# A change to a kernel

A Trainium2 kernel in Tile. Each change is traced through the code before it is run; then its result is given, and at the end why.

## The inputs

From the reference program:

~~~python
D_MODEL = 1024
BATCH = 1
SEQ = 512
DEPTH = 2
GRID_W = 64
CTX_LEN = 256
HEAD_DIM = 64
NA_HEADS = 8
NA_WIDTH = NA_HEADS * HEAD_DIM
WIN_R = 8
WIN_C = 16
GQA_Q_HEADS = 8
GQA_KV_HEADS = 2
GQA_GROUP = GQA_Q_HEADS // GQA_KV_HEADS
GQA_WIDTH = GQA_Q_HEADS * HEAD_DIM
GQA_KV_WIDTH = GQA_KV_HEADS * HEAD_DIM
Q_BLOCK = 128
ROPE_THETA = 10000.0
ROT_AXIS = HEAD_DIM // 2
EPS = 1e-6
SPLIT_SIZES = (NA_WIDTH, NA_WIDTH, GQA_KV_WIDTH, GQA_KV_WIDTH,
               NA_WIDTH, GQA_WIDTH, NA_WIDTH, GQA_WIDTH, D_MODEL, D_MODEL)
KV_COLS = 2 * NA_WIDTH + 2 * GQA_KV_WIDTH
IN_COLS = sum(SPLIT_SIZES)
kernel_name = "hybrid_na_gqa_prefix_dit"
_drawn_inputs = setup_inputs
def setup_inputs(seed: int = 0) -> dict:
    key = jax.random.key(seed)
    ks = jax.random.split(key, 16)
    f32 = jnp.float32
    nrm = lambda k, shape, s: jax.random.normal(k, shape, f32) * s
    return {
        "x": nrm(ks[0], (BATCH, SEQ, D_MODEL), 1.0),
        "c": nrm(ks[1], (BATCH, D_MODEL), 1.0),
        "ctx": nrm(ks[2], (BATCH, CTX_LEN, D_MODEL), 1.0),
        "c_ctx": nrm(ks[3], (D_MODEL,), 1.0),
        "w_ada": nrm(ks[4], (DEPTH, D_MODEL, 3 * D_MODEL), D_MODEL ** -0.5),
        "b_ada": nrm(ks[5], (DEPTH, 3 * D_MODEL), 0.02),
        "norm_g": 1.0 + nrm(ks[6], (DEPTH, D_MODEL), 0.05),
        "w_in": nrm(ks[7], (DEPTH, D_MODEL, IN_COLS), D_MODEL ** -0.5),
        "q_norm_a": 1.0 + nrm(ks[8], (DEPTH, HEAD_DIM), 0.05),
        "k_norm_a": 1.0 + nrm(ks[9], (DEPTH, HEAD_DIM), 0.05),
        "q_norm_b": 1.0 + nrm(ks[10], (DEPTH, HEAD_DIM), 0.05),
        "k_norm_b": 1.0 + nrm(ks[11], (DEPTH, HEAD_DIM), 0.05),
        "rpb": nrm(ks[12], (DEPTH, NA_HEADS, 2 * WIN_R - 1, 2 * WIN_C - 1), 0.1),
        "w_o_a": nrm(ks[13], (DEPTH, NA_WIDTH, D_MODEL), NA_WIDTH ** -0.5),
        "w_o_b": nrm(ks[14], (DEPTH, GQA_WIDTH, D_MODEL), GQA_WIDTH ** -0.5),
        "w_out": nrm(ks[15], (DEPTH, D_MODEL, D_MODEL), D_MODEL ** -0.5),
    }
def setup_inputs(seed=0):
    import zlib
    import numpy as np
    out = dict(_drawn_inputs(seed))
    spreads = {}
    factors = {'b_ada': 3.645,
     'norm_g': 3.98,
     'q_norm_a': 8.0,
     'k_norm_a': 8.0,
     'q_norm_b': 8.0,
     'k_norm_b': 8.0,
     'rpb': 8.0}
    for name, (base, spread) in spreads.items():
        noise = np.random.default_rng([zlib.crc32(name.encode()), seed]).standard_normal(out[name].shape)
        drawn = base * np.exp(spread * noise) if base else spread * noise
        out[name] = __import__('jax').numpy.asarray(drawn.astype(out[name].dtype))
    for name, factor in factors.items():
        out[name] = (out[name] * factor).astype(out[name].dtype)
    return out
~~~

## The kernel

This version passes the check below. Parts that the changes do not touch are left out, as marked.

~~~python
from contextlib import ExitStack
import concourse.bass as bass
import concourse.tile as tile
from concourse import mybir
from concourse._compat import with_exitstack
F32 = mybir.dt.float32
F32R = mybir.dt.float32r
BF16 = mybir.dt.bfloat16
AF = mybir.ActivationFunctionType
ALU = mybir.AluOpType
AX = mybir.AxisListType.X
DM = 1024
# ... lines 13 to 15 left out
HD = 64
GRID_W = 64
ROWS = 8
KT = DM // 128
EPS = 1e-6
NEG = -1.0e30
NP_NA = (7, 8)
STAGE_T = (1, 2)
NP_GQ = (10, 11)
NT_NA, NT_GQ = 2, 2
NA_POOL = (1, 3)
GQ_POOL = (1, 3)
# ... lines 28 to 36 stand in the diff
def R(ap):
    return ap.bitcast(F32R)
def F(ap):
    return ap.bitcast(F32)
@with_exitstack
def hybrid_kernel(es: ExitStack, tc, x, ctx, cvec, w_ada, w_ada0, small, gvec, w_in, w_o_a, w_o_b, w_out,
                  bias_int, bias_edge, rope, ident_d, out):
    nc = tc.nc
    V, S, G, T = nc.vector, nc.scalar, nc.gpsimd, nc.tensor
    cp = es.enter_context(tc.tile_pool(name="cp", bufs=1))
    bigp = es.enter_context(tc.tile_pool(name="bigp", bufs=9))
    wp = es.enter_context(tc.tile_pool(name="wp", bufs=8))
    sp = es.enter_context(tc.tile_pool(name="sp", bufs=3))
    ztp = es.enter_context(tc.tile_pool(name="ztp", bufs=2))
    drp = es.enter_context(tc.tile_pool(name="drp", bufs=1, space=bass.MemoryType.DRAM))
    uid = [0]
    def nm(s):
        uid[0] += 1
        return f"{s}_{uid[0]}"
    def big(name):
        return bigp.tile([128, 3072], F32, tag="big", name=nm(name))
    pm = {}
    def ps_pool(stack, kind, bufs, cols):
        pool = tc.tile_pool(name=nm("ps" + kind), bufs=bufs, space=bass.MemoryType.PSUM, reuse_waits="tile")
        pm[kind] = (stack.enter_context(pool), cols)
# ... lines 62 to 64 left out
    def open_ps(x=0, **kinds):
# ... lines 66 to 71 left out
        for kind, (bufs, cols) in kinds.items():
            ps_pool(pm["es"], kind, bufs, cols)
    def psw(n=512, kind="w"):
        if kind == "w":
            kind = "f" if pm["i"] % pm["n"] == 0 else "x"
            pm["i"] += 1
        pool, cols = pm[kind]
        return pool.tile([128, cols], F32, tag=kind, name=nm("ps" + kind))[:, :n]
    x0, ctx0 = x[0], ctx[0]
    o_lat = out[0].rearrange("(r c) d -> c r d", c=GRID_W)
    xs1 = drp.tile([NLAT, DM], F32, name="xs1")
    zs = drp.tile([128, 4, NTOK], F32, name="zs")
    gd = [drp.tile([16, 128], F32, name=f"gd{i}") for i in range(2)]
    cd = drp.tile([16, 128], F32, name="cd")
    gs = [drp.tile([128, 4, NTOK], F32, name=f"gs{c}") for c in range(4)]
    def x_src(t):
        if t < 4:
            return x0[128 * t:128 * t + 128, :]
        return ctx0[(t - 4) * 128:(t - 3) * 128, :]
    es_n = ExitStack()
    open_ps(x=5)
    ident = cp.tile([128, 128], F32, name="ident")
    st_es = ExitStack()
    stp = st_es.enter_context(tc.tile_pool(name="stp", bufs=1))
    crow = stp.tile([16, 128], F32, name="crow")
# ... lines 97 to 137 stand in the diff
        row = lambda a: a.unsqueeze(1).to_broadcast([128, 2, n])
# ... lines 139 to 174 stand in the diff
            cb[h] = pool.tile([128, 2, 512], F32, tag="cb", name=nm("cb"), bufs=1)
            for v in range(nv):
                src = cd[8 * v + 4 * h:8 * v + 4 * h + 4].rearrange("k p -> (k p)").unsqueeze(0)
                nc.sync.dma_start(cb[h][:, v, :], src.to_broadcast([128, 512]))
        def load_tile(h, i):
            cb["w"] = pool.tile([128, 512], F32, tag="rawb", name=nm("rawb"), bufs=2)
            nc.sync.dma_start(cb["w"], w_ada[l, h, i])
        def dot(h, i, v):
            if v == 0:
                load_tile(h, i)
            w = cb["w"]
            o = w if v == nv - 1 else pool.tile([128, 512], BF16, tag="junk", name=nm("junk"), bufs=1)
            behind(ON_DVE, lambda: V.tensor_tensor_reduce(o, w, cb[h][:, v, :], 1.0, 0.0, ALU.mult, ALU.add,
                                                          asum[:, i, h, v:v + 1]))
        res = []
        for h in halves:
            res += [lambda h=h: load(h)] + [lambda h=h, i=i, v=v: dot(h, i, v) for i in tiles for v in range(nv)]
        return res
    def ada_sum(a, b, nv):
        s = sp.tile([128, b - a, 2], F32, tag="as", name=nm("as"), bufs=1)
        V.tensor_tensor(s[:, :, 0:nv], asum[:, a:b, 0, 0:nv], asum[:, a:b, 1, 0:nv], ALU.add)
        return s
    def ada_mod(l):
        mod_finish(l, ada_sum(0, 16, 2).rearrange("p (a k) v -> p a k v", a=2), 0, 8)
    def ada_gate(l, nv):
        g = sp.tile([128, 2, 8], F32, tag="ag", name=nm("ag"), bufs=1)
        n = 8 * nv
        V.tensor_tensor(g[:, 0:nv], ada_sum(16, 24, nv)[:, :, 0:nv].rearrange("p k v -> p v k"),
                        gcol[:, 52 + 8 * l:60 + 8 * l].unsqueeze(1).to_broadcast([128, nv, 8]), ALU.add)
        V.tensor_scalar(g[:, 0:nv], g[:, 0:nv], 0.5, None, ALU.mult)
        nc.sync.dma_start(gd[l][0:n].rearrange("n p -> p n"), g[:, 0:nv].rearrange("p v k -> p (v k)"))
    def rstd(ss, n, eps_n, w):
        a = sp.tile([128, 8], F32, tag="rsa", name=nm("rsa"))
        G.tensor_scalar(a[:, :w], ss, eps_n, None, ALU.add)
        b = sp.tile([128, 8], F32, tag="rsb", name=nm("rsb"))
        G.tensor_tensor(b[:, :w], a[:, :w], ehalf[:, :w], ALU.pow)
        return b[:, :w]
    def make_hx(l, t, xt, hx, pool):
        full = pool.tile([128, 8, 128], F32, tag="full", name=nm("full"), bufs=2)
        ss = sp.tile([128, 1], F32, tag="ss1", name=nm("ss1"))
        S.activation(full.rearrange("p a b -> p (a b)"), xt, AF.Square, accum_out=ss)
        rs = rstd(ss, 1, DM * EPS, 1)
        y = pool.tile([128, DM], F32, tag="y", name=nm("y"), bufs=1)
        V.tensor_scalar(y, xt, rs, None, ALU.mult)
        v = 0 if t < 4 else 1
        full = pool.tile([128, 8, 128], F32, tag="full", name=nm("full"), bufs=2)
        for h in range(2):
            pt = psw(512, "t")
            for k in range(4):
                T.transpose(pt[:, 128 * k:128 * k + 128], y[:, 512 * h + 128 * k:512 * h + 128 * k + 128], ident)
            for k in range(4):
                kk = 4 * h + k
                S.activation(full[:, kk, :], pt[:, 128 * k:128 * k + 128], AF.Identity,
                             bias=modc[:, l, v, kk:kk + 1], scale=modc[:, l, v, 8 + kk:9 + kk])
            hi = hx[0][h].rearrange("p (k n) -> p k n", k=4)[:, :, 128 * t:128 * t + 128]
# ... lines 230 to 258 stand in the diff
        for k in range(k0, k0 + nk):
            raw = raw_tile()
            nc.sync.dma_start(raw[:, :n], src[128 * k:128 * k + 128, col0:col0 + n])
            hi = pool.tile([128, 512], F32R, tag="whi" + x, name=nm("whi"), bufs=bufs)
            S.copy(hi[:, :n], raw[:, :n])
            lo = pool.tile([128, 512], F32R, tag="wlo" + x, name=nm("wlo"), bufs=bufs)
            e = lo_eng(k)
            e.tensor_tensor(lo[:, :n], raw[:, :n], F(hi[:, :n]), ALU.subtract)
            res.append((hi, lo))
        return res
    def load_w2(src, col0, nk, lo_eng):
        res = []
        for i in range(nk // 2):
            raw = raw_tile()
            nc.sync.dma_start(raw.rearrange("p (k n) -> p k n", k=2),
                              src[256 * i:256 * i + 256, col0:col0 + 256].rearrange("(k p) n -> p k n", k=2))
            hi = wp.tile([128, 512], F32R, tag="whi", name=nm("whi"), bufs=8)
            S.copy(hi, raw)
            lo = wp.tile([128, 512], F32R, tag="wlo", name=nm("wlo"), bufs=8)
            lo_eng(i).tensor_tensor(lo, raw, F(hi), ALU.subtract)
            res += [(hi[:, c:c + 256], lo[:, c:c + 256]) for c in (0, 256)]
        return res
    pool_lo = lambda k: G
    bq_lo = lambda k: G if k % 4 == 0 else V
    mix_lo = lambda k: V if k % 2 == 1 else G
    def hx_k(hx, part, k):
        return hx[part][k // 4].rearrange("p (k n) -> p k n", k=4)[:, k % 4, :]
    def mm3(ps, lhs, rhs, first, last):
        T.matmul(ps, lhs[0], rhs[0], start=first, stop=False)
        T.matmul(ps, lhs[0], rhs[1], start=False, stop=False)
        T.matmul(ps, lhs[1], rhs[0], start=False, stop=last)
    def tok_mm(ps, w, n, a, t, k0, k1):
        for k in range(k0, k1):
            hi, lo = a(0, k), a(1, k)
            mm3(ps, (R(hi[:, 128 * t:128 * t + 128]), R(lo[:, 128 * t:128 * t + 128])),
                (w[k][0][:, :n], w[k][1][:, :n]), k == 0, k == KT - 1)
    def tok_proj(w, n, a, t, evac):
        ps = psw(n)
        tok_mm(ps, w, n, a, t, 0, KT)
        evac(t, ps)
        turn_late(hp["lag"])
    def chan_proj(w, f, a, n0, n1, evac):
        ps = psw(n1 - n0)
        nk = len(w)
        for k in range(nk):
            hi, lo = a(0, k), a(1, k)
# ... lines 305 to 324 stand in the diff
            behind(ON_PE, hp["late"].pop(0))
    def run(fill, n):
        for _ in range(min(n, len(fill))):
            fill.pop(0)()
    def head_rstd(ps, nh):
        sq = hp["p"].tile([128, 512], F32, tag="sq", name=nm("sq"), bufs=2)
        S.activation(sq[:, :64 * nh], ps, AF.Square)
        ss = sp.tile([128, 8], F32, tag="ss8", name=nm("ss8"))
        V.tensor_reduce(ss[:, :nh], sq[:, :64 * nh].rearrange("p (h d) -> p h d", d=64), AX, ALU.add)
        return rstd(ss[:, :nh], nh, HD * EPS, nh)
    def mul_heads(dst, ps, rs, nh):
        V.tensor_tensor(dst.rearrange("p (h d) -> p h d", d=64),
                        ps.rearrange("p (h d) -> p h d", d=64),
                        rs.unsqueeze(2).to_broadcast([128, nh, 64]), ALU.mult)
    def to_channels(*a):
        hp["late"].append(lambda: turn(*a))
    def turn(y, npair, dst, t, perm, g):
        n = 128 * npair
        pt = psw(n, "t")
        for j in range(npair):
            T.transpose(pt[:, 128 * j:128 * j + 128], y[:, 128 * j:128 * j + 128], ident)
        if perm and t in (0, 3):
            src = pt.rearrange("p (j s n) -> p j s n", j=npair, s=2)
# ... lines 348 to 352 left out
        else:
            c0 = 128 * t + (64 if perm and t < 4 else 0)
            src = pt.rearrange("p (j n) -> p j n", j=npair)
            d = dst[:, :, c0:c0 + 128]
        if g is None:
            S.copy(d, src)
        else:
            S.activation(d, src, AF.Copy, scale=g)
    def evac_na(dst, perm, g, bufs=2, copy=None):
        def f(t, ps):
            y = hp["p"].tile([128, 512], F32, tag="y", name=nm("y"), bufs=bufs)
            if copy is not None:
                copy(t)(y, ps)
                ps = y
            rs = head_rstd(ps, 8)
            mul_heads(y, ps, rs, 8)
            to_channels(y, 4, dst, t, perm, g)
        return f
    def split_v(ps, hi, lo, hi_src=None):
        S.copy(R(hi), ps)
        V.tensor_tensor(R(lo), ps, hi, ALU.subtract)
    def evac_va(dsts):
        def f(t, ps):
# ... lines 376 to 378 left out
            hi, lo = d[:, :, 0:4:3, :], d[:, :, 1:3, :]
            split_v(s, hi, lo)
        return f
    def rope_heads(npair, ps, rs, ta, tb, dst, t):
        nh, n = 2 * npair, 128 * npair
        y = hp["p"].tile([128, 512], F32, tag="ry", name=nm("ry"), bufs=2)
        mul_heads(y[:, :n], ps, rs, nh)
        r = hp["p"].tile([128, n], F32, tag=f"rr{npair}", name=nm("rr"), bufs=4 if npair == 1 else 3)
        yv = y[:, :n].rearrange("p (h d) -> p h d", d=64)
        rv = r[:, :n].rearrange("p (h d) -> p h d", d=64)
        V.tensor_tensor(rv, yv, ta.unsqueeze(1).to_broadcast([128, nh, 64]), ALU.mult)
        if tb is not None:
            G.tensor_tensor(yv, yv, tb.unsqueeze(1).to_broadcast([128, nh, 64]), ALU.mult)
            rg = r[:, :n].rearrange("p (g s j) -> p g s j", s=2, j=16)
# ... lines 393 to 399 stand in the diff
        a_hx = lambda part, k: hx_k(hx, part, k)
        spans = [(0, 512), (512, 768)] if first else [(0, 512)]
        W = w_in[l]
        nv = 2 if first else 1
        def gate_steps(halves, pool):
            return (ada_steps(l, range(16, 24), halves, nv, pool)
# ... lines 406 to 412 stand in the diff
                if spill is None:
                    d = dst().rearrange("p (f n) -> p f n", f=4)[:, f, n0:n1]
                else:
                    d = ztp.tile([128, 512], F32, tag="zt", name=nm("zt"))[:, :n1 - n0]
                S.activation(d, ps, AF.Tanh, scale=0.5)
                if silu:
                    V.scalar_tensor_tensor(d, d, 1.0, ps, ALU.add, ALU.mult)
                if spill is not None:
                    nc.sync.dma_start(spill[:, f, n0:n1], d)
            res = []
            for i in range(2):
                st = {}
                def ld(i=i, st=st):
                    st["w"] = load_w2(W, col0 + 256 * i, KT, eng)
                res.append((ld, [lambda f=f, n0=n0, n1=n1, i=i, st=st:
                                 chan_proj(st["w"], f, a_hx, n0, n1, lambda f, a, b, ps: evac(2 * i + f, a, b, ps))
                                 for f in range(2) for n0, n1 in spans]))
            return res
        def in_order(chunks):
            res = [ld for ld, _ in chunks[:2]]
            for i, (_, pieces) in enumerate(chunks):
                res += pieces
                if i + 2 < len(chunks):
                    res.append(chunks[i + 2][0])
# ... lines 437 to 439 left out
        def g_chunks(c):
            col0 = (C_GA, C_GB, C_GA + 512, C_GB + 512)[c]
            return fill_chunks(col0, None, gs[c], False, mix_lo)
        gated = {}
        def hilo_tiles(name):
            return [big(name + part).rearrange("p (f n) -> p f n", f=4) for part in "hl"]
        def hilo(src, dst, fs):
            sv = src.rearrange("p (f n) -> p f n", f=4)
            for f in fs:
                S.copy(R(dst[0][:, f, :ntok]), sv[:, f, :ntok])
                G.tensor_tensor(R(dst[1][:, f, :ntok]), sv[:, f, :ntok], dst[0][:, f, :ntok], ALU.subtract)
        def load_tg(c):
            nc.sync.dma_start(tg[c].rearrange("p (f n) -> p f n", f=4)[:, :, :ntok], gs[c][:, :, :ntok])
        def o_chunks(br, prepare, evac):
            src = (w_o_a if br == "a" else w_o_b)[l]
            act = lambda part, k: gated[br][part][:, k, :]
            res = []
            for i in range(4):
                st = {}
                def ld(i=i, st=st):
                    st["w"] = load_w2(src, 256 * i, 4, mix_lo)
                pieces = [lambda f=f, n0=n0, n1=n1, i=i, st=st:
                          chan_proj(st["w"], f, act, n0, n1, lambda f, a, b, ps: evac(2 * i + f, a, b, ps))
                          for f in range(2) for n0, n1 in spans]
                res.append((ld, ([prepare] if i == 0 and prepare else []) + pieces))
            return res
        def prepare():
            gated["a"] = hilo_tiles("ga")
            hilo(za, gated["a"], range(4))
            for c in (0, 2):
                tg[c] = big("tg")
                load_tg(c)
        def tg_part(c, f, n0, n1):
            return tg[2 * (f // 4) + c].rearrange("p (f n) -> p f n", f=4)[:, f % 4, n0:n1]
        def evac_a(f, n0, n1, ps):
            a = tg_part(0, f, n0, n1)
            V.scalar_tensor_tensor(a, a, 1.0, ps, ALU.add, ALU.mult)
# ... lines 477 to 498 stand in the diff
            ev = evac_na(kav, False, gk, 5, lambda t: V.tensor_copy if t % 2 else S.copy)
            for t in range(5):
                ev(t, pss[t])
            hp["lag"] = 4
            bg = ada_steps(1, range(16), (0,), 2, hp["p"])
        else:
            hp["p"] = bgp_es.enter_context(tc.tile_pool(name=f"cp{l}", bufs=1, reuse_waits="tile"))
            w = load_w(W, C_AK, 512, KT, mix_lo)
            hp["lag"] = 2
            for t in range(6):
                tok_proj(w, 512, a_hx, t, evac_na(kav, False, gk, 4))
            bg = gate_steps((0, 1), hp["p"])
            run(bg, 1)
        per_bg = -(-len(bg) // (2 + qt))
        va = [big("va0"), big("va1")]
        w = load_w(W, C_AV, 512, KT, mix_lo)
        for t in range(6):
            tok_proj(w, 512, a_hx, t, evac_va(va))
            if first:
                if t == 0:
                    ev(5, pss[5])
# ... lines 520 to 522 left out
        qav = big("qa").rearrange("p (j n) -> p j n", j=4)
        w = load_w(W, C_AQ, 512, KT, mix_lo, own=hp["p"])
        za = big("za")
        fill = fill_chunks(C_AZ, lambda: za, None, True, mix_lo) + fill_chunks(C_BZ, None, zs, True, mix_lo)
# ... lines 527 to 531 left out
        for t in range(qt):
            tok_proj(w, 512, a_hx, t, evac_na(qav, True, gq, 5 if first else 4))
# ... lines 534 to 540 left out
        if True:
            def softmax_tail(p, n, r, pieces, eng=None):
                V.reciprocal(r, r)
                for i, (c0, c1) in enumerate(pieces):
                    if eng is None:
                        V.tensor_scalar(p[:, c0:c1], p[:, c0:c1], r[:, i:i + 1], 0.5, ALU.mult, ALU.mult)
                    else:
                        G.tensor_scalar(r[:, i:i + 1], r[:, i:i + 1], 0.5, None, ALU.mult)
                        G.tensor_tensor(p[:, c0:c1], p[:, c0:c1],
                                        r[:, i:i + 1].to_broadcast([128, c1 - c0]), ALU.mult)
            def transpose_split(blocks, n0=0, n1=512):
                pt = psw(512, "t")
                for src, c0 in blocks:
                    if c0 is None:
                        T.transpose(pt.rearrange("p (s n) -> p s n", n=64)[:, 0:8:7, :], src, ident)
                    else:
                        T.transpose(pt[:, c0:c0 + 128], src, ident)
                hi = att["p"].tile([128, 512], F32R, tag="pth", name=nm("pth"), bufs=att["nt"])
                lo = att["p"].tile([128, 512], F32R, tag="ptl", name=nm("ptl"), bufs=att["nt"])
                S.copy(hi[:, n0:n1], pt[:, n0:n1])
                V.tensor_tensor(lo[:, n0:n1], pt[:, n0:n1], F(hi[:, n0:n1]), ALU.subtract)
                return hi, lo
            def head_out(po, e, dst):
                n = dst.shape[-1]
                m, o = 64 * e, 64 * (1 - e)
                t1 = att["p"].tile([128, 512], F32, tag="ho", name=nm("ho"), bufs=1)
                S.copy(t1[m:m + 64, :n], po[o:o + 64, :n])
                V.tensor_tensor(t1[m:m + 64, :n], po[m:m + 64, :n], t1[m:m + 64, :n], ALU.add)
                G.tensor_tensor(dst, dst, t1[m:m + 64, :n], ALU.mult)
            def rows(a, half):
                return a[64 * half:64 * half + 64]
            def k_tile(e, zero):
                kh = att["p"].tile([128, 768], F32R, tag=f"kh{e}", name=nm("kh"), bufs=1)
                kl = att["p"].tile([128, 768], F32R, tag=f"kl{e}", name=nm("kl"), bufs=1)
                if zero:
                    V.tensor_scalar(rows(kl, 1 - e).rearrange("p (a b) -> p a b", b=128),
                                    rows(ident, 1 - e).unsqueeze(1).to_broadcast([64, 6, 128]),
                                    0.0, None, ALU.mult)
                return kh, kl
            def stage_k(src, e, kh, kl, dup):
                k = rows(src, e)
                V.tensor_copy(rows(kh, e), k)
                S.copy(rows(kh, 1 - e), k)
                G.tensor_tensor(rows(kl, e), k, F(rows(kh, e)), ALU.subtract)
# ... lines 585 to 599 left out
            def ctx_scores(q, kh, kl):
                pss = ps_score()
# ... lines 602 to 613 left out
            def ctx_values(p, vsl, dst, e):
                hi, lo = transpose_split(
# ... lines 616 to 626 left out
            def open_att(name, width, n_p, n_t):
                st = ExitStack()
                att["p"] = st.enter_context(tc.tile_pool(name=name, bufs=2, reuse_waits="tile"))
# ... lines 630 to 644 left out
            def na_scores(h, q, kh, kl):
                load_bias(h)
                ps_ = []
                for i in range(4):
                    pss = ps_score()
# ... lines 650 to 666 left out
                    S.activation(p[:, :512], p[:, :512], AF.Exp, bias=mx[:, 0:1], scale=-1.0,
                                 accum_out=r[:, 0:1])
# ... lines 669 to 672 left out
            def na_values(h, ps_):
# ... lines 674 to 679 left out
                for k in range(2):
                    c0 = 256 + 128 * k
                    hi, lo = transpose_split(
# ... lines 683 to 686 left out
                hi, lo = transpose_split([(pe[:, 0:128], None), (p0[:, 0:128], 64), (p0[:, 128:256], 192),
# ... lines 688 to 691 left out
                hi, lo = transpose_split([(pe[:, 128:256], None), (p1[:, 128:256], 64), (p2[:, 0:128], 192),
# ... lines 693 to 751 left out
            gk = R(big("gk")).rearrange("p (a n) -> p a n", a=4)
            gkt = [(gk[:, 2 * e], gk[:, 2 * e + 1]) for e in range(2)]
            def evac_bkv(t, ps):
                rs = head_rstd(ps[:, 0:128], 2)
# ... lines 756 to 777 left out
            def evac_bq(t, ps):
                rs = head_rstd(ps, 8)
# ... lines 780 to 797 left out
            def gq_scores(q, kh, kl):
                ps_ = []
                for i in range(4):
                    pss = ps_score(768)
# ... lines 802 to 805 left out
                    V.tensor_reduce(mx[:, 0:1], pss, AX, ALU.max, negate=True)
                    r = sp.tile([128, 2], F32, tag="r", name=nm("r"), bufs=8)
                    S.activation(p, pss, AF.Exp, bias=mx[:, 0:1], accum_out=r[:, 0:1])
                    softmax_tail(p, 768, r[:, 0:1], [(0, 768)], G if i in GQ_POOL else None)
                    ps_.append(p)
                    run(att["bg"], 1)
                return ps_
            def gq_values(h, ps_):
                e, kv = h % 2, h // 4
                def vsl(t):
                    return R(vb[:, t, kv, 64 * e:64 * e + 128])
                po = psw(512, "v")
                for k in range(6):
                    hi, lo = transpose_split([(pp[:, 128 * k:128 * k + 128], 128 * i)
                                              for i, pp in enumerate(ps_)])
                    T.matmul(po, vsl(k), hi, start=k == 0, stop=False)
                    T.matmul(po, vsl(k), lo, start=False, stop=k == 5)
# ... lines 823 to 825 left out
            def gq_first(h):
# ... lines 827 to 829 left out
                return ps_, ctx_scores(q, kh, kl) if first else None
            def early():
                for c in (1, 3):
                    tg[c] = big("tg")
# ... lines 834 to 836 left out
            bg = gate_steps((1,), att["p"]) if first else []
            pipeline(fill, 8, gq_first, values_of(zb, gq_values), early, bg)
            gq_es.close()
        with tc.tile_pool(name=f"mrg{l}", bufs=1, reuse_waits="tile") as mp:
            open_ps(x=5)
            extra = lambda name: mp.tile([128, 3072], F32, tag="extra", name=nm(name))
            gv = mp.tile([128, nv, DM], F32, tag="gate", name=nm("gate"), bufs=1)
            for v in range(nv):
                src = gd[l][8 * v:8 * v + 8].rearrange("k p -> (k p)").unsqueeze(0)
                nc.sync.dma_start(gv[:, v, :], src.to_broadcast([128, DM]))
            hilo(zb, gated["b"], [3])
            mg = []
            def evac_b(f, n0, n1, ps):
                a, b = tg_part(0, f, n0, n1), tg_part(1, f, n0, n1)
                V.scalar_tensor_tensor(b, b, 1.0, ps, ALU.add, ALU.mult)
                V.tensor_tensor(a, a, b, ALU.add)
                hi, lo = [m[:, f % 4, n0:n1] for m in mg[f // 4]]
                S.copy(R(hi), a)
                V.tensor_tensor(R(lo), a, hi, ALU.subtract)
            chunks = o_chunks("b", None, evac_b)
            chunks[0][0]()
            for i in range(4):
                if i < 3:
                    chunks[i + 1][0]()
                if i % 2 == 0:
                    mg.append(hilo_tiles("m"))
                for piece in chunks[i][1]:
                    piece()
            nt = 6 if first else 4
            xv = [a.rearrange("p (t n) -> p t n", t=3) for a in (big("xt0"), extra("xt1"))]
            xts = []
            for t in range(nt):
                xt = xv[t // 3][:, t % 3, :]
                nc.sync.dma_start(xt, x_src(t) if first else xs1[128 * t:128 * t + 128, :])
                xts.append(xt)
            a_m = lambda part, k: mg[k // 4][part][:, k % 4, :]
            bg = ada_steps(1, range(16), (1,), 2, mp) + [lambda: ada_mod(1)] if first else []
            run(bg, 1)
            per_bg = -(-len(bg) // nt)
            for n in range(2):
                w = load_w(w_out[l], 512 * n, 512, KT, mix_lo)
                def evac_o(t, ps, n=n):
                    cs = slice(512 * n, 512 * n + 512)
                    t1 = mp.tile([128, 512], F32, tag="t1", name=nm("t1"), bufs=2)
                    V.tensor_tensor(t1, ps, gv[:, 0 if t < 4 else 1, cs], ALU.mult)
                    xt = xts[t]
                    V.tensor_tensor(xt[:, cs], xt[:, cs], t1, ALU.add)
                    if not first:
                        nc.sync.dma_start(o_lat[16 * t:16 * t + 16][:, :, cs], xt[:, cs])
                    elif n == 1:
                        if t < 4:
                            nc.sync.dma_start(xs1[128 * t:128 * t + 128, :], xt)
                        late.append(lambda: make_hx(1, t, xt, nxt(), mp))
                late = []
                for t in range(nt):
                    tok_proj(w, 512, a_m, t, evac_o)
# ... lines 893 to 924 stand in the diff
_OUTS = [((1, 512, 1024), 'float32')]
def _layout(inputs):
    import numpy as np
    d = {k: np.asarray(v) for k, v in inputs.items()}
    rpb = d.pop('rpb')
    d['cvec'] = np.concatenate([d['c'].reshape(8, 128), d['c_ctx'].reshape(8, 128)])
    d['x'] = d['x'].reshape(1, ROWS, GRID_W, DM).transpose(0, 2, 1, 3).reshape(1, NLAT, DM)
    a0 = d['w_ada'][0].reshape(8, 128, 3, 8, 128)[:, :, :2]
    parts = []
    for k0, k1 in PARTS:
        a = a0[:, :, :, k0:k1].transpose(1, 0, 2, 3, 4).reshape(128, k1 - k0, 2048)
        parts.append(a.transpose(1, 0, 2))
    d['w_ada0'] = np.concatenate(parts)
# ... lines 938 to 954 left out
    row, col = (tok % 8).astype(np.float32), (tok // 8).astype(np.float32)
    cs, sn = [], []
    for pos in (row, col):
        ang = pos[:, None] * inv[None, :]
        cc, ss = np.cos(ang).astype(np.float32), np.sin(ang).astype(np.float32)
        cs += [cc, cc]
        sn += [ss, -ss]
    tab = np.stack([np.concatenate(cs, 1), np.concatenate(sn, 1)])
    d['rope'] = np.ascontiguousarray(tab.reshape(2, 4, 128, 64).transpose(2, 0, 1, 3))
    d['ident'] = np.eye(128, dtype=np.float32)
    return d
def kernel(**inputs):
# ... lines 967 to 974 left out
    for name in _INS:
        a = _np.ascontiguousarray(inputs[name])
        arrays[f"in_{name}_dram"] = a
        args.append(nc.dram_tensor(f"in_{name}_dram", a.shape, _mybir.dt.from_np(a.dtype), kind="ExternalInput").ap())
    for i, (shape, dtype) in enumerate(_OUTS):
        dt = _mybir.dt.from_np(_np.dtype(dtype))
        args.append(nc.dram_tensor(f"out_{i}_dram", shape, dt, kind="ExternalOutput").ap())
# ... lines 982 to 986 left out
~~~

## The check

Each version is built for the chip and then run in the instruction-level simulator with its race detector on. The run must end, and the outputs must be finite and agree with the reference within bounds. A version can fail by a data race, a semaphore race, a deadlock, NaN or inf, wrong values, a read of memory that it has not written, or a refusal by the build. The simulator fills memory that was never written with NaN and refuses most reads of bytes that still belong to an earlier tile. Tile gives a tile its slot at its first write; tiles of one tag take their slots in the order in which the code first writes them, while other ready work may be reordered; a deadlock over slots is found when the kernel is built.

## Change 1, to the kernel above

~~~diff
--- before.py
+++ after.py
@@ -28,9 +28,10 @@
 GATES = (3, 3)
 PRE_NA, PRE_GQ = 1, 2
 ON_PE, ON_DVE = mybir.EngineType.PE, mybir.EngineType.DVE
+ON_ACT, ON_POOL = mybir.EngineType.Activation, mybir.EngineType.Pool
 AT = (2, 3)
-PARTS = ((0, 1), (1, 3), (3, 5), (5, 7), (7, 8))
-START = 2
+PARTS = ((0, 1), (1, 2), (2, 4), (4, 6), (6, 8))
+TURN = (1, 3)
 XB, RX = 6, 2
 C_AK, C_AV, C_BKV, C_AQ, C_BQ, C_AZ, C_BZ, C_GA, C_GB = (
     0, 512, 1024, 1280, 1792, 2304, 2816, 3328, 4352)
@@ -97,41 +98,71 @@
     stg = stp.tile([68, 128], F32, name="stg")
     hx0 = [[big("hx") for _ in range(2)] for _ in range(2)]
     yT = [big("yT") for _ in range(2)]
-    xts0 = []
+    xts0, xe0 = [], []
     npool = es_n.enter_context(tc.tile_pool(name="nrm", bufs=2, reuse_waits="tile"))
     def load_x(t):
-        xt = npool.tile([128, DM], F32, tag="x", name=nm("x"), bufs=XB)
-        nc.sync.dma_start(xt, x_src(t))
-        xts0.append(xt)
-    load_x(0)
+        xe = npool.tile([128, DM + 1], F32, tag="x", name=nm("x"), bufs=XB)
+        G.memset(xe[:, DM:DM + 1], (DM * EPS) ** 0.5)
+        xe0.append(xe)
+        xts0.append(xe[:, 0:DM])
+        nc.sync.dma_start(xts0[t], x_src(t))
     S.dma_start(ident, ident_d)
     S.dma_start(stg, small)
+    load_x(0)
     nc.sync.dma_start(crow, cvec)
     load_x(1)
+    ada_w, raw0 = {}, []
+    def ada_load(k):
+        w = (npool.tile([128, 2048], F32, tag="rawx", name=nm("rawx"), bufs=RX) if k % 2 == 0
+             else big("rawy")[:, 0:2048])
+        nc.sync.dma_start(w, w_ada0[k])
+        ada_w[k] = w
+    def raw_tile():
+        return wp.tile([128, 512], F32, tag="raw", name=nm("raw"), bufs=3)
+    def load_raw(k):
+        raw0.append(raw_tile())
+        nc.sync.dma_start(raw0[k], w_in[0][128 * k:128 * k + 128, C_AK:C_AK + 512])
+    ada_load(0)
+    load_raw(0)
+    for t in range(2, 6):
+        load_x(t)
+    for k in (1, 2):
+        ada_load(k)
+        load_raw(k)
+    ada_load(3)
     ehalf = cp.tile([128, 8], F32, name="ehalf")
     G.memset(ehalf, -0.5)
     cth = stp.tile([16, 128], F32, name="cth")
-    S.activation(cth, crow, AF.Tanh, scale=0.5)
     csl = stp.tile([16, 128], F32, name="csl")
-    V.scalar_tensor_tensor(csl, cth, 1.0, crow, ALU.add, ALU.mult)
-    V.tensor_scalar(csl, csl, 0.5, None, ALU.mult)
     asum = cp.tile([128, 24, 2, 2], F32, name="asum")
     scol = stp.tile([128, 8, 32], F32, name="scol")
+    gcol = cp.tile([128, 68], F32, name="gcol")
+    bsc = cp.tile([128, 2, 8], F32, name="bsc")
+    g32 = cp.tile([128, 2, 8], F32, name="g32")
+    zero = stp.tile([128, 256], F32, name="zero")
+    V.memset(zero, 0.0)
+    S.activation(cth, zero[0:16, 0:128], AF.Tanh)
     V.memset(scol, 0.0)
-    pt = psw(16, "t")
-    T.transpose(pt, csl, ident[0:16, 0:16])
-    V.tensor_copy(scol[:, :, 0:2], pt.rearrange("p (v k) -> p k v", v=2))
-    gcol = cp.tile([128, 68], F32, name="gcol")
-    pt = psw(68, "t")
-    T.transpose(pt, stg, ident[0:68, 0:68])
-    V.tensor_copy(gcol, pt)
-    bsc = cp.tile([128, 2, 8], F32, name="bsc")
-    V.tensor_scalar(bsc, gcol[:, 0:32].rearrange("p (l a k) -> p l a k", l=2, a=2)[:, :, 1, :], 1.0, None, ALU.add)
-    g32 = cp.tile([128, 2, 8], F32, name="g32")
-    V.tensor_scalar(g32, gcol[:, 32:48].rearrange("p (l k) -> p l k", l=2), 32.0, None, ALU.mult)
+    def wake(n, cols):
+        pt = psw(512, "t")
+        for i in range(n):
+            T.matmul(pt[:, :cols], zero[:, 0:128], zero[:, :cols], start=True, stop=True)
+    def tanh():
+        S.activation(cth, crow, AF.Tanh, scale=0.5)
+    def silu():
+        V.scalar_tensor_tensor(csl, cth, 1.0, crow, ALU.add, ALU.mult)
+        V.tensor_scalar(csl, csl, 0.5, None, ALU.mult)
+    def silu_b():
+        pt = psw(16, "t")
+        T.transpose(pt, csl, ident[0:16, 0:16])
+        V.tensor_copy(scol[:, :, 0:2], pt.rearrange("p (v k) -> p k v", v=2))
+    def constants():
+        pt = psw(68, "t")
+        T.transpose(pt, stg, ident[0:68, 0:68])
+        V.tensor_copy(gcol, pt)
+        V.tensor_scalar(bsc, gcol[:, 0:32].rearrange("p (l a k) -> p l a k", l=2, a=2)[:, :, 1, :], 1.0, None, ALU.add)
+        V.tensor_scalar(g32, gcol[:, 32:48].rearrange("p (l k) -> p l k", l=2), 32.0, None, ALU.mult)
     modc = cp.tile([128, 2, 2, 16], F32, name="modc")
-    def raw_tile():
-        return wp.tile([128, 512], F32, tag="raw", name=nm("raw"), bufs=3)
     def mod_finish(l, sums, k0, k1):
         n = k1 - k0
         sh, sc = modc[:, l, :, k0:k1], modc[:, l, :, 8 + k0:8 + k1]
@@ -139,36 +170,33 @@
         V.tensor_tensor(sh, sums[:, 0].rearrange("p k v -> p v k"), row(gcol[:, 16 * l + k0:16 * l + k1]), ALU.add)
         V.tensor_tensor(sc, sums[:, 1].rearrange("p k v -> p v k"), row(bsc[:, l, k0:k1]), ALU.add)
         V.tensor_tensor(sc, sc, row(g32[:, l, k0:k1]), ALU.mult)
-    def ada_load(q, pool):
-        ws, (k0, k1) = [], PARTS[q]
-        for k in range(k0, k1):
-            w = (pool.tile([128, 2048], F32, tag="rawx", name=nm("rawx"), bufs=RX) if k % 2 == 0
-                 else big("rawy")[:, 0:2048])
-            nc.sync.dma_start(w, w_ada0[k])
-            w = w.rearrange("p (i n) -> p i n", n=256 * (k1 - k0))
-            ws += [w[:, i, :] for i in range(w.shape[1])]
-        return ws
     ada_row = []
-    def ada_part(q, ws, pool):
+    def ada_part(q):
         k0, k1 = PARTS[q]
         m = k1 - k0
         pt = psw(256 * m, "t")
-        for i, w in enumerate(ws):
+        ws = [(ada_w[k].rearrange("p (i n) -> p i n", n=256 * m), i) for k in range(k0, k1) for i in range(8 // m)]
+        for i, (w, c) in enumerate(ws):
             j = i % 4
-            T.matmul(pt[32 * j:32 * j + 32], scol[:, i, :], w, start=i < 4, stop=i > 3)
-        row = pool.tile([128, 512], F32, tag="row", name=nm("row"), bufs=1)
-        S.copy(row[:, :256 * m], pt)
-        return row
-    def ada_turn(q, row, pool):
+            T.matmul(pt[32 * j:32 * j + 32], scol[:, i, :], w[:, c, :], start=i < 4, stop=i > 3)
+        def rest():
+            row = npool.tile([128, 512], F32, tag="row", name=nm("row"), bufs=1)
+            S.copy(row[:, :256 * m], pt)
+            ada_row.append(row)
+        return rest
+    def ada_turn(q):
         k0, k1 = PARTS[q]
         m = k1 - k0
+        row = ada_row.pop()
         pt = psw(256 * m, "t")
         for f in range(2 * m):
             T.transpose(pt[:, 128 * f:128 * f + 128], row[:, 128 * f:128 * f + 128], ident)
-        sums = pool.tile([128, 2, 2, 2], F32, tag="sums", name=nm("sums"))
-        V.tensor_reduce(sums.rearrange("p a f v -> p (a f) v") if m == 2 else sums[:, :, 0],
-                        pt.rearrange("p (f j v) -> p f v j", f=2 * m, j=4)[:, :, 0:2, :], AX, ALU.add)
-        mod_finish(0, sums[:, :, 0:m], k0, k1)
+        def rest():
+            sums = npool.tile([128, 2, 2, 2], F32, tag="sums", name=nm("sums"))
+            V.tensor_reduce(sums.rearrange("p a f v -> p (a f) v") if m == 2 else sums[:, :, 0],
+                            pt.rearrange("p (f j v) -> p f v j", f=2 * m, j=4)[:, :, 0:2, :], AX, ALU.add)
+            mod_finish(0, sums[:, :, 0:m], k0, k1)
+        return rest
     def ada_steps(l, tiles, halves, nv, pool):
         cb = {}
         def load(h):
@@ -230,29 +258,37 @@
             lo = hx[1][h].rearrange("p (k n) -> p k n", k=4)[:, :, 128 * t:128 * t + 128]
             V.tensor_copy(R(hi), full[:, 4 * h:4 * h + 4, :])
             V.tensor_tensor(R(lo), full[:, 4 * h:4 * h + 4, :], hi, ALU.subtract)
-    def start_y(t, pool, yT):
-        xt = xts0[t]
-        junk = pool.tile([128, DM], F32, tag="junk", name=nm("junk"), bufs=1)
+    def start_ss(t):
+        junk = npool.tile([128, DM + 1], F32, tag="junk", name=nm("junk"), bufs=1)
         ss = sp.tile([128, 1], F32, tag="ss1", name=nm("ss1"))
-        S.activation(junk, xt, AF.Square, accum_out=ss)
-        rs = rstd(ss, 1, DM * EPS, 1)
-        V.tensor_scalar(xt, xt, rs, None, ALU.mult)
-        for h in range(2):
-            pt = psw(512, "t")
-            for k in range(4):
-                T.transpose(pt[:, 128 * k:128 * k + 128], xt[:, 512 * h + 128 * k:512 * h + 128 * k + 128], ident)
-            d = yT[h].rearrange("p (k n) -> p k n", k=4)[:, :, 128 * t:128 * t + 128]
-            (S.copy if h else V.tensor_copy)(d, pt.rearrange("p (k n) -> p k n", k=4))
-    def start_mod(k, yT, hx, cuts):
+        S.activation(junk, xe0[t], AF.Square, accum_out=ss)
+        def rest():
+            G.tensor_tensor(ss, ss, ehalf[:, 0:1], ALU.pow)
+            V.tensor_scalar(xts0[t], xts0[t], ss, None, ALU.mult)
+        return rest
+    def start_turn(t, h):
+        pt = psw(512, "t")
+        for k in range(4):
+            T.transpose(pt[:, 128 * k:128 * k + 128], xts0[t][:, 512 * h + 128 * k:512 * h + 128 * k + 128], ident)
+        return lambda copy: copy(yT[h].rearrange("p (k n) -> p k n", k=4)[:, :, 128 * t:128 * t + 128],
+                                 pt.rearrange("p (k n) -> p k n", k=4))
+    def start_mod(k, n0, n1, eng=None):
         d = yT[k // 4].rearrange("p (k n) -> p k n", k=4)[:, k % 4, :]
-        hi, lo = hx_k(hx, 0, k), hx_k(hx, 1, k)
-        for n0, n1 in zip(cuts, cuts[1:]):
-            for v, (c0, c1) in enumerate(((n0, min(n1, 512)), (max(n0, 512), n1))):
-                if c0 < c1:
-                    V.tensor_scalar(d[:, c0:c1], d[:, c0:c1], modc[:, 0, v, 8 + k:9 + k], modc[:, 0, v, k:k + 1],
-                                    ALU.mult, ALU.add)
-            S.copy(R(hi[:, n0:n1]), d[:, n0:n1])
-            (G if k % 3 == 2 else V).tensor_tensor(R(lo[:, n0:n1]), d[:, n0:n1], hi[:, n0:n1], ALU.subtract)
+        hi, lo = hx_k(hx0, 0, k), hx_k(hx0, 1, k)
+        for v, (c0, c1) in enumerate(((n0, min(n1, 512)), (max(n0, 512), n1))):
+            if c0 < c1:
+                V.tensor_scalar(d[:, c0:c1], d[:, c0:c1], modc[:, 0, v, 8 + k:9 + k], modc[:, 0, v, k:k + 1],
+                                ALU.mult, ALU.add)
+        S.copy(R(hi[:, n0:n1]), d[:, n0:n1])
+        return lambda e: e.tensor_tensor(R(lo[:, n0:n1]), d[:, n0:n1], hi[:, n0:n1], ALU.subtract)
+    def split_hi(raw):
+        hi = wp.tile([128, 512], F32R, tag="whi", name=nm("whi"), bufs=8)
+        S.copy(hi, raw)
+        return hi
+    def split_lo(raw, hi, eng):
+        lo = wp.tile([128, 512], F32R, tag="wlo", name=nm("wlo"), bufs=8)
+        eng.tensor_tensor(lo, raw, F(hi), ALU.subtract)
+        return hi, lo
     def load_w(src, col0, n, nk, lo_eng, k0=0, own=None, bufs=8):
         pool, x = (wp, "") if own is None else (own, "x")
         res = []
@@ -305,20 +341,17 @@
             mm3(ps, (w[k][0][:, 128 * f:128 * f + 128], w[k][1][:, 128 * f:128 * f + 128]),
                 (R(hi[:, n0:n1]), R(lo[:, n0:n1])), k == 0, k == nk - 1)
         evac(f, n0, n1, ps)
-    def start_mods(k):
-        cuts = (0, 256, 512, 768) if k < START else (0, 768)
-        for i in range(len(cuts) - 1):
-            start_mod(k, yT, hx0, cuts[i:i + 2])
     hp = {"late": [], "lag": 0}
     def behind(engine, fn):
         ins = nc.cur_bb.bb.instructions
         n = len(ins)
-        last = next(i.name for i in ins[::-1] if i.engine == engine)
+        last = next((i.name for i in ins[::-1] if i.engine == engine), None)
         fn()
         for i in nc.cur_bb.bb.instructions[n:]:
             if i.engine == engine:
-                tc.add_manual_dep(i, last, mybir.DependencyInfo(
-                    mybir.DependencyClass.NoSync, mybir.DependencyReason.DATA), reason="program order")
+                if last is not None:
+                    tc.add_manual_dep(i, last, mybir.DependencyInfo(
+                        mybir.DependencyClass.NoSync, mybir.DependencyReason.DATA), reason="program order")
                 last = i.name
     def turn_late(n):
         while len(hp["late"]) > n:
@@ -393,7 +426,7 @@
             yg = y[:, :n].rearrange("p (g s j) -> p g s j", s=2, j=16)
             V.tensor_tensor(rg, rg, yg[:, :, ::-1, :], ALU.add)
         to_channels(r, npair, dst, t, False, None)
-    def layer(l, hx, nxt, mid):
+    def layer(l, hx, nxt, start):
         first = l == 0
         ntok = NTOK if first else NLAT
         qt = 6 if first else 4
@@ -406,7 +439,10 @@
                     + ([lambda: ada_gate(l, nv)] if 1 in halves else []))
         gq = gcol[:, 48 + 2 * l:49 + 2 * l]
         gk = cp.tile([128, 1], F32, name=nm("gk"))
-        V.tensor_scalar(gk, gcol[:, 49 + 2 * l:50 + 2 * l], 8.0, None, ALU.mult)
+        def scale_gk():
+            V.tensor_scalar(gk, gcol[:, 49 + 2 * l:50 + 2 * l], 8.0, None, ALU.mult)
+        if not first:
+            scale_gk()
         att = {}
         def fill_chunks(col0, dst, spill, silu, eng):
             def evac(f, n0, n1, ps):
@@ -477,22 +513,8 @@
         bgp_es = ExitStack()
         kav = big("ka").rearrange("p (j n) -> p j n", j=4)
         if first:
-            w, pss = [], [psw() for t in range(6)]
-            for q, (k0, k1) in enumerate(PARTS):
-                mid(q, lambda: w.extend(load_w(W, C_AK, 512, k1 - k0, mix_lo, k0)))
-                for k in range(k0, k1):
-                    start_mods(k)
-                for t in range(6):
-                    mm = lambda: tok_mm(pss[t], w, 512, a_hx, t, k0, k1)
-                    if t < AT[0] + 1:
-                        mm()
-                    else:
-                        behind(ON_PE, mm)
-                    if q + 1 < len(PARTS):
-                        if t == AT[0]:
-                            behind(ON_PE, lambda: ada_row.append(ada_part(q + 1, ada_w.pop(q + 1), npool)))
-                        elif t == AT[1]:
-                            behind(ON_PE, lambda: ada_turn(q + 1, ada_row.pop(), npool))
+            w, pss = start()
+            scale_gk()
             es_n.close()
             st_es.close()
             hp["p"] = bgp_es.enter_context(tc.tile_pool(name=f"cp{l}", bufs=1, reuse_waits="tile"))
@@ -893,32 +915,117 @@
                     run(bg, per_bg)
                     run(late, len(late) - 1)
                 run(late, len(late))
-    ada_w = {}
-    def start_part(q, load):
-        if q == 0:
-            ada_w[0] = ada_load(0, npool)
-            load()
-            for t in range(2, 6):
-                load_x(t)
-            ada_w[1] = ada_load(1, npool)
-            for t in range(2):
-                start_y(t, npool, yT)
-        else:
-            load()
-            if q + 1 < len(PARTS):
-                ada_w[q + 1] = ada_load(q + 1, npool)
-            else:
-                nc.sync.dma_start(cd, csl)
-        if q == 0:
-            ada_turn(0, ada_part(0, ada_w.pop(0), npool), npool)
-            for t in range(2, 6):
-                start_y(t, npool, yT)
+    def in_turn(fn):
+        for e in (ON_PE, ON_DVE, ON_ACT, ON_POOL):
+            fn = lambda e=e, fn=fn: behind(e, fn)
+        fn()
+    def start():
+        w, pss, later = [], [], list(range(1, 6))
+        def prod(k, t):
+            if k == 0:
+                pss.append(psw())
+            tok_mm(pss[t], w, 512, lambda part, k: hx_k(hx0, part, k), t, k, k + 1)
+        def body():
+            wake(6, 256)
+            norm0 = start_ss(0)
+            tanh()
+            norm0()
+            silu()
+            norm1 = start_ss(1)
+            silu_b()
+            constants()
+            out0 = start_turn(0, 0)
+            wake(1, 256)
+            row0 = ada_part(0)
+            out0(S.copy)
+            norm1()
+            out1 = start_turn(1, 0)
+            hi0 = split_hi(raw0[0])
+            row0()
+            mod0 = ada_turn(0)
+            wake(3, 256)
+            out1(V.tensor_copy)
+            norm2 = start_ss(2)
+            mod0()
+            lo = start_mod(0, 0, 256)
+            w.append(split_lo(raw0[0], hi0, V))
+            norm2()
+            norm3 = start_ss(3)
+            out2 = start_turn(2, 0)
+            lo(V)
+            prod(0, 0)
+            norm4 = start_ss(4)
+            norm3()
+            prod(0, 1)
+            out3 = start_turn(3, 0)
+            out2(V.tensor_copy)
+            norm5 = start_ss(5)
+            norm4()
+            out4 = start_turn(4, 0)
+            out3(S.copy)
+            lo = start_mod(0, 256, 512)
+            norm5()
+            prod(0, 2)
+            out4(S.copy)
+            out5 = start_turn(5, 0)
+            lo(V)
+            prod(0, 3)
+            row1 = ada_part(1)
+            out5(V.tensor_copy)
+            hi1 = split_hi(raw0[1])
+            row1()
+            lo = start_mod(0, 512, 768)
+            mod1 = ada_turn(1)
+            prod(0, 4)
+            lo(V)
+            mod1()
+            los = [start_mod(1, 0, 256)]
+            w.append(split_lo(raw0[1], hi1, V))
+            prod(0, 5)
+            out = start_turn(0, 1)
+            los += [start_mod(1, 256, 512)]
+            los.pop(0)(V)
+            out(S.copy)
+            los += [start_mod(1, 512, 768)]
+            los.pop(0)(V)
+            los.pop(0)(V)
+            load_raw(3)
+            ada_load(4)
+            for k in range(1, KT):
+                q = next(i for i, (k0, k1) in enumerate(PARTS) if k0 <= k < k1)
+                more = k == PARTS[q][0] and q + 1 < len(PARTS)
+                pieces = [(256 * i, 256 * i + 256) for i in range(3)]
+                for t in range(6):
+                    prod(k, t)
+                    if more and t == TURN[0]:
+                        row = ada_part(q + 1)
+                        row()
+                    if more and t == TURN[1]:
+                        ada_turn(q + 1)()
+                    if k + 1 < KT:
+                        if k == 1:
+                            if t > 2:
+                                start_mod(k + 1, *pieces.pop(0))(V)
+                        elif t < 3:
+                            start_mod(k + 1, *pieces.pop(0))(V)
+                        if t == 2:
+                            w.append(split_lo(raw0[k + 1], split_hi(raw0[k + 1]), V))
+                    if k < 4 and (k > 1 or t == 0) and t % 3 == 0 and later:
+                        start_turn(later.pop(0), 1)(S.copy)
+                    if t == 4 and k + 3 < KT:
+                        load_raw(k + 3)
+                        if k + 4 < KT:
+                            ada_load(k + 4)
+                if k == 3:
+                    nc.sync.dma_start(cd, csl)
+        in_turn(body)
+        return w, pss
     hx1 = []
     def nxt():
         if not hx1:
             hx1.extend([[big("hx") for _ in range(2)] for _ in range(2)])
         return hx1
-    layer(0, hx0, nxt, start_part)
+    layer(0, hx0, nxt, start)
     layer(1, hx1, None, None)
 _INS = ['x', 'ctx', 'cvec', 'w_ada', 'w_ada0', 'small', 'gvec', 'w_in', 'w_o_a', 'w_o_b', 'w_out',
         'bias_int', 'bias_edge', 'rope', 'ident']
~~~

### Trace

1. The hunks in order.
 - Constants: `ON_ACT`, `ON_POOL` and `TURN` are added, `START` goes, and PARTS becomes (0,1),(1,2),(2,4),(4,6),(6,8).
 - Prologue: x tiles are 1025 wide with a memset last column. `ada_load` and `raw_tile` move up, and `load_raw` is new. DMAs for x, rawx, rawy and raw are issued early. `zero`, `wake`, `silu`, `silu_b` and `constants` are new.
 - `ada_part` and `ada_turn` each return a closure `rest` holding the evacuation.
 - `start_y` is split into `start_ss` and `start_turn`. `start_mod` takes one column range and returns a closure for lo. `split_hi` and `split_lo` are new (tags whi, wlo).
 - `start_mods` goes; `behind` accepts an engine with no earlier instruction.
 - `layer`: gk scaling is deferred, and `start()` replaces the loop.
 - `start_part` is replaced by `in_turn` and `start` with `body`.

2. x tile. `G.memset(xe[:, DM:DM + 1], (DM * EPS) ** 0.5)` writes column 1024 and the DMA writes 0:1024, so the two are disjoint. Squaring all 1025 columns with `accum_out=ss` gives the sum plus DM*EPS, and pow −0.5 on GpSimd matches the old `rstd`. `junk` is 1025 wide too. The arithmetic is unchanged.

3. raw slots, bufs=3. Are any reloaded too early? raw0[0..2] fill the slots in the prologue. `load_raw(3)` comes after `split_lo(raw0[0], hi0, V)` and `split_lo(raw0[1], hi1, V)`. In the loop, at t==4, k=1 loads 4 after raw0[2] is split at t==2; k=2 loads 5, k=3 loads 6, k=4 loads 7, and k=5 gives 8, which is excluded. Each reuse follows its readers in code.

4. ada tiles. rawx (RX=2) holds 0 and 2, then 4 after `ada_part(0)` has read 0, then 6 at k=2 after part 2 read tile 2 at k=1. For rawy in `big`: 4 hx, 2 yT and 3 rawy make 9 slots. Tile 7 is loaded at k=3, t=4, and tile 1 was read by `ada_part(1)` well before. kav is written only after `start()` returns. No slot cycle shows here.

5. ada_w and modc, who writes before the first read? Part 2 (tiles 2, 3) runs at k=1, t=1 and its turn at t=3. `start_mod(2, ...)` at k=1 runs only for t>2, after the turn in the same trip. Part 3 runs at k=2 with tiles 4 and 5, loaded before the loop and at k=1, t=4. Part 4 runs at k=4 with 6 and 7. Mods for 4 start at k=3 and for 6 at k=5, both after their turns. These close.

6. PSUM tag "t". The lines of `open_ps` are left out, so the buf count is unseen. As written, at most two tiles await evacuation at once, for example `out0` beside part 0, `out2` beside `out3`, `out5` beside `row1`. The fillers from `wake` have no reader. Nothing printed decides against it.

7. Now `body`, step by step for k=0. `start_mod(k, n0, n1)` scales d and writes `R(hi[:, n0:n1])`, and returns the lambda that writes `R(lo[:, n0:n1])`; lo stays unwritten until that lambda is called. `prod(0, t)` calls `tok_mm`, which passes `R(lo[:, 128 * t:128 * t + 128])` as lhs[1], read by `T.matmul(ps, lhs[1], rhs[0], ...)`.
 - `lo = start_mod(0, 0, 256)`, then `lo(V)`, then `prod(0, 0)` and `prod(0, 1)`: columns 0:256, written.
 - `lo = start_mod(0, 256, 512)`, `norm5()`, `prod(0, 2)`, `out4(S.copy)`, `out5 = ...`, `lo(V)`, `prod(0, 3)`. Does `prod(0, 2)` read written lo? It reads columns 256:384 of hx0[1][0] for k=0. The only writer is the `lo(V)` three lines later. Could the previous `lo(V)` have covered it? That call covered 0:256 only.
 So the matmul reads lo columns that nothing has written. Tile derives dependencies from traced order, so it sees the read first and the later write as a WAR: no scheduling can put the write ahead. `in_turn` also pins program order per engine.

8. The same at `lo = start_mod(0, 512, 768)`, `mod1 = ada_turn(1)`, `prod(0, 4)`, `lo(V)`: t=4 reads lo columns 512:640 before they are written. `prod(0, 5)` comes after. For k=1 all three entries of `los` are popped before the loop, so that channel is whole.

9. Whose bytes are they? hx0[1][0] was given its `big` slot at the first `lo(V)`. The earlier `big` tiles, rawy 1 and 3, `yT[0]` and `hx0[0][0]`, are still live, and at most nine slots are in use, so the slot is fresh and holds NaN at 256:384.

10. Second half of yT. `later` = 1..5, popped where `k < 4 and (k > 1 or t == 0) and t % 3 == 0`: k=1,t=0 → 1; k=2,t=0 → 2; k=2,t=3 → 3; k=3,t=0 → 4; k=3,t=3 → 5. Meanwhile k=3 runs `start_mod(4, ...)` at t=0,1,2. At t=2 it takes (512, 768) of yT[1], whose columns 640:768 are written only by the turn of tile 5 at t=3. That is another read of unwritten columns, and tile 5 then lands unmodulated over them. The ranges (0,256) and (256,512) have tiles 0 to 3 in place.

11. The other places. `wake` reads `zero`, memset before. `cth` is written twice and read only after the second `tanh()`. `csl` is written by `silu()` before `silu_b` and before `cd`. The `behind` guard prevents a StopIteration for an engine with no instructions. `scale_gk` for the first layer follows `constants()`.

12. Ranking: the earliest fault is `prod(0, 2)` reading lo columns 256:384 before `lo(V)`, certain on every schedule, followed by `prod(0, 4)` and the yT[1] read at k=3. All are reads of never-written memory, met ahead of any NaN in an output. The forecast is a failure as an unwritten read, with NaN as the nearest alternative label.

Verdict before the run: it reads memory that it has not written, or goes out of bounds (chance of passing: 3 in 100).

### Result

The version read memory that it had not written, or went out of bounds.

~~~text
RuntimeError: Attempt to read data for sbuf tensor hx_6_98 (id: 11) accessed memory that's uninitialized
~~~

## Trying a fix

Step 7 found it: `hx_6_98` is likely `hx0[1][0]`, whose columns 256:384 `prod(0, 2)` reads before `lo(V)`. Steps 8 and 10 name the same slip before `prod(0, 4)` and in `yT[1]`. A repair must write each range before its reader; for `yT[1]`, turning tile 5 earlier does so.

~~~diff
--- before.py
+++ after.py
@@ -966,8 +966,8 @@
             lo = start_mod(0, 256, 512)
             norm5()
+            lo(V)
             prod(0, 2)
             out4(S.copy)
             out5 = start_turn(5, 0)
-            lo(V)
             prod(0, 3)
             row1 = ada_part(1)
@@ -977,6 +977,6 @@
             lo = start_mod(0, 512, 768)
             mod1 = ada_turn(1)
+            lo(V)
             prod(0, 4)
-            lo(V)
             mod1()
             los = [start_mod(1, 0, 256)]
@@ -1011,5 +1011,5 @@
                         if t == 2:
                             w.append(split_lo(raw0[k + 1], split_hi(raw0[k + 1]), V))
-                    if k < 4 and (k > 1 or t == 0) and t % 3 == 0 and later:
+                    if k < 4 and t % 3 == 0 and later:
                         start_turn(later.pop(0), 1)(S.copy)
                     if t == 4 and k + 3 < KT:
~~~

Both lo ranges now precede their products. `later` turns tiles 1 and 2 at `k == 1`, 3 and 4 at `k == 2`, and 5 at `k == 3`, `t == 0`, before `start_mod(4, 512, 768)` at `t == 2`. Tile counts are unchanged, and each added turn is evacuated at once. No reordered instruction waits on a later one of its engine. What remains is a hidden fault in left-out lines, such as the tag "t" count; passing is likely. Chance of passing: 86 in 100.

The patched version passed the check.

The pass confirms that the three hunks together clear the unwritten read; none was tested alone, so the hunk for `later` is not proven by itself, and the patched version was not run on a chip. This is a cure. On TensorE, the turn of `out5` now stands behind a matmul that waits for `lo(V)`, and in the loop the second-half turns of tiles 2 to 5 each come one place earlier; the rest of the interleaving stays. The number in the tile's name rests on left-out lines, but in the printed order `hx0[1][0]` is the only `hx` tile with a read ahead of its write: `start_mod` writes hi at once, and for every `k` above 0 lo is written before its products.

## Why change 1 failed

A read that the code traces before the write of its bytes is ordered as a read first: Tile makes the later write wait for it, so no schedule repairs it. That follows from how dependencies are taken from traced order, and the stop in the simulator agrees. Before the change, `start_mod` wrote d, hi and lo of a range in one call, and every tile was turned by `start_y` before the modulation began, so no product or modulation could come ahead of its operand.

A chip would be harmed too (not run): the matmul would multiply whatever bytes lay in that slot.

The trace in hindsight. The forecast made before the first run was right. Step 7 decided it by following which columns each `lo(V)` covers; step 8 holds for `prod(0, 4)`. Step 10 also holds in the code, though no run showed it alone, since the earlier read stopped the simulator. The patched version closes it by dropping `(k > 1 or t == 0)`, so that tile 5 is turned at k=3, t=0. Step 6 left the buf count of tag "t" open; the pass shows that the count suffices for the patched order, but not what it is.

To carry over. When a function that wrote a buffer is split so that part of the write sits in a returned closure, list for each consumer the columns it reads and check that the call of that closure, not its creation, stands before it. Do the same for a producer that a loop now issues piece by piece, as the loop does with the turns in `later`.
